# Mixer input path: RMS norm moved behind the projections, rotary pairs exchanged by a partition shuffle, head reordered in both layers

A Trainium2 kernel in Tile, reviewed for correctness before it was run.

## The reference

~~~python
import jax, jax.numpy as jnp
from jax import lax
import numpy as np
D_MODEL = 1024
BATCH = 1
SEQ = 512
DEPTH = 2
N_HEADS = 8
N_KV_HEADS = 2
HEAD_DIM = 64
ATTN_WIDTH = N_HEADS * HEAD_DIM
KV_WIDTH = N_KV_HEADS * HEAD_DIM
WINDOW = 128
BLOCK = 128
ROPE_DIM = HEAD_DIM // 4
ROPE_THETA = 500000.0
CONV_WIDTH = D_MODEL - ATTN_WIDTH
CONV_K = 3
MIX_WIDTH = ATTN_WIDTH + CONV_WIDTH
IN_WIDTH = ATTN_WIDTH + 2 * KV_WIDTH + 3 * CONV_WIDTH
SPLITS = (ATTN_WIDTH, ATTN_WIDTH + KV_WIDTH, ATTN_WIDTH + 2 * KV_WIDTH,
          ATTN_WIDTH + 2 * KV_WIDTH + CONV_WIDTH, ATTN_WIDTH + 2 * KV_WIDTH + 2 * CONV_WIDTH)
N_EXPERT_GROUPS = 4
EXPERTS_PER_GROUP = 8
N_EXPERTS = N_EXPERT_GROUPS * EXPERTS_PER_GROUP
TOP_K = 2
D_EXPERT = 512
MOE_BLOCK = 256
EPS = 1e-6
NEG_INF = -1e30
kernel_name = "hymba_style_hybrid_encoder"
def rmsnorm(x, g):
    xf = x.astype(jnp.float32)
    y = xf * lax.rsqrt(jnp.mean(xf * xf, axis=-1, keepdims=True) + EPS)
    return (y * g.astype(jnp.float32)).astype(x.dtype)
def rope_tables(seq):
    pos = jnp.arange(seq, dtype=jnp.float32)
    inv_freq = ROPE_THETA ** (-jnp.arange(0, ROPE_DIM, 2, dtype=jnp.float32) / ROPE_DIM)
    ang = pos[:, None] * inv_freq[None, :]
    return jnp.cos(ang)[:, None, :], jnp.sin(ang)[:, None, :]
def partial_rope(x, cos, sin):
    half = ROPE_DIM // 2
    xf = x.astype(jnp.float32)
    x1, x2, rest = xf[..., :half], xf[..., half:ROPE_DIM], xf[..., ROPE_DIM:]
    out = jnp.concatenate([x1 * cos - x2 * sin, x2 * cos + x1 * sin, rest], axis=-1)
    return out.astype(x.dtype)
def windowed_gqa_with_sink(q, k, v, sink):
    b, s = q.shape[0], q.shape[1]
    nb = s // BLOCK
    grp = N_HEADS // N_KV_HEADS
    qb = q.reshape(b, nb, BLOCK, N_KV_HEADS, grp, HEAD_DIM)
    def band(t):
        tp = jnp.pad(t, ((0, 0), (BLOCK, BLOCK), (0, 0), (0, 0)))
        tp = tp.reshape(b, nb + 2, BLOCK, N_KV_HEADS, HEAD_DIM)
        return jnp.concatenate([tp[:, :-2], tp[:, 1:-1], tp[:, 2:]], axis=2)
    kb, vb = band(k), band(v)
    scores = jnp.einsum('bnqhgd,bnkhd->bnhgqk', qb, kb,
                        preferred_element_type=jnp.float32) * (HEAD_DIM ** -0.5)
    qi = jnp.arange(BLOCK)[:, None]
    kj = jnp.arange(3 * BLOCK)[None, :]
    k_pos = (jnp.arange(nb)[:, None, None] - 1) * BLOCK + kj
    mask = (jnp.abs(kj - BLOCK - qi) <= WINDOW) & (k_pos >= 0) & (k_pos < s)
    scores = jnp.where(mask[None, :, None, None], scores, NEG_INF)
    sink_col = jnp.broadcast_to(
        sink.astype(jnp.float32).reshape(N_KV_HEADS, grp)[None, None, :, :, None, None],
        scores.shape[:-1] + (1,))
    probs = jax.nn.softmax(jnp.concatenate([scores, sink_col], axis=-1), axis=-1)[..., :-1]
    out = jnp.einsum('bnhgqk,bnkhd->bnqhgd', probs.astype(v.dtype), vb)
    return out.reshape(b, s, ATTN_WIDTH)
def centred_short_conv(u, w):
    up = jnp.pad(u, ((0, 0), (1, 1), (0, 0)))
    return up[:, :-2] * w[0] + up[:, 1:-1] * w[1] + up[:, 2:] * w[2]
def hybrid_mixer(h, w_in, sink, conv_w, g_attn, g_conv, w_out, cos, sin):
    b, s, _ = h.shape
    proj = h @ w_in
    q, k, v, gate_b, gate_c, u = jnp.split(proj, SPLITS, axis=-1)
    q = partial_rope(q.reshape(b, s, N_HEADS, HEAD_DIM), cos, sin)
    k = partial_rope(k.reshape(b, s, N_KV_HEADS, HEAD_DIM), cos, sin)
    v = v.reshape(b, s, N_KV_HEADS, HEAD_DIM)
    y_attn = windowed_gqa_with_sink(q, k, v, sink)
    y_conv = gate_b * centred_short_conv(gate_c * u, conv_w)
    y = jnp.concatenate([rmsnorm(y_attn, g_attn), rmsnorm(y_conv, g_conv)], axis=-1)
    return y @ w_out
def hierarchical_moe(h, w_rg, b_rg, w_re, b_re, w_gate, w_up, w_down):
    b, s, d = h.shape
    t = b * s
    xf = h.reshape(t, d)
    group_logits = (xf @ w_rg).astype(jnp.float32) + b_rg.astype(jnp.float32)
    group_prob = jax.nn.softmax(group_logits, axis=-1)
    grp = jnp.argmax(group_logits, axis=-1)
    p_grp = jnp.take_along_axis(group_prob, grp[:, None], axis=-1)
    expert_logits = ((xf @ w_re).astype(jnp.float32) + b_re.astype(jnp.float32)
                     ).reshape(t, N_EXPERT_GROUPS, EXPERTS_PER_GROUP)
    in_group = jnp.take_along_axis(expert_logits, grp[:, None, None], axis=1)[:, 0]
    top_logit, top_local = lax.top_k(in_group, TOP_K)
    gates = p_grp * jax.nn.softmax(top_logit, axis=-1)
    experts = grp[:, None] * EXPERTS_PER_GROUP + top_local
    a = t * TOP_K
    flat_e = experts.reshape(a)
    flat_tok = jnp.arange(a, dtype=jnp.int32) // TOP_K
    flat_g = gates.reshape(a)
    order = jnp.argsort(flat_e)
    e_sorted, tok_sorted, g_sorted = flat_e[order], flat_tok[order], flat_g[order]
    counts = jnp.bincount(flat_e, length=N_EXPERTS)
    starts = jnp.cumsum(counts) - counts
    padded = (counts + MOE_BLOCK - 1) // MOE_BLOCK * MOE_BLOCK
    padded_end = jnp.cumsum(padded)
    dest = (padded_end - padded)[e_sorted] + jnp.arange(a) - starts[e_sorted]
    n_blocks = -(-a // MOE_BLOCK) + N_EXPERTS
    cap = n_blocks * MOE_BLOCK
    slot_tok = jnp.zeros((cap,), jnp.int32).at[dest].set(tok_sorted)
    block_expert = jnp.minimum(
        jnp.searchsorted(padded_end, jnp.arange(n_blocks) * MOE_BLOCK, side='right'),
        N_EXPERTS - 1)
    x_slots = xf[slot_tok].reshape(n_blocks, MOE_BLOCK, d)
    def expert_block(args):
        xb, e = args
        return (jax.nn.silu(xb @ w_gate[e]) * (xb @ w_up[e])) @ w_down[e]
    y_slots = lax.map(expert_block, (x_slots, block_expert)).reshape(cap, d)
    y_assign = y_slots[dest] * g_sorted[:, None].astype(h.dtype)
    y = jax.ops.segment_sum(y_assign, tok_sorted, num_segments=t)
    return y.reshape(b, s, d)
def setup_inputs(seed: int = 0) -> dict:
    key = jax.random.key(seed)
    ks = jax.random.split(key, 17)
    f32 = jnp.float32
    nrm = lambda k, shape, scale: jax.random.normal(k, shape, f32) * scale
    res_scale = (2.0 * DEPTH) ** -0.5
    return {
        "x": nrm(ks[0], (BATCH, SEQ, D_MODEL), 1.0),
        "norm_mix": 1.0 + nrm(ks[1], (DEPTH, D_MODEL), 0.02),
        "w_in": nrm(ks[2], (DEPTH, D_MODEL, IN_WIDTH), D_MODEL ** -0.5),
        "attn_sink": nrm(ks[3], (DEPTH, N_HEADS), 0.5),
        "conv_w": nrm(ks[4], (DEPTH, CONV_K, CONV_WIDTH), CONV_K ** -0.5),
        "norm_attn_out": 1.0 + nrm(ks[5], (DEPTH, ATTN_WIDTH), 0.02),
        "norm_conv_out": 1.0 + nrm(ks[6], (DEPTH, CONV_WIDTH), 0.02),
        "w_out": nrm(ks[7], (DEPTH, MIX_WIDTH, D_MODEL), MIX_WIDTH ** -0.5 * res_scale),
        "norm_ffn": 1.0 + nrm(ks[8], (DEPTH, D_MODEL), 0.02),
        "w_router_group": nrm(ks[9], (DEPTH, D_MODEL, N_EXPERT_GROUPS), D_MODEL ** -0.5),
        "b_router_group": nrm(ks[10], (DEPTH, N_EXPERT_GROUPS), 0.01),
        "w_router_expert": nrm(ks[11], (DEPTH, D_MODEL, N_EXPERTS), D_MODEL ** -0.5),
        "b_router_expert": nrm(ks[12], (DEPTH, N_EXPERTS), 0.01),
        "w_expert_gate": nrm(ks[13], (DEPTH, N_EXPERTS, D_MODEL, D_EXPERT), D_MODEL ** -0.5),
        "w_expert_up": nrm(ks[14], (DEPTH, N_EXPERTS, D_MODEL, D_EXPERT), D_MODEL ** -0.5),
        "w_expert_down": nrm(ks[15], (DEPTH, N_EXPERTS, D_EXPERT, D_MODEL), D_EXPERT ** -0.5 * res_scale),
        "norm_final": 1.0 + nrm(ks[16], (D_MODEL,), 0.02),
    }
def reference(x, norm_mix, w_in, attn_sink, conv_w, norm_attn_out, norm_conv_out, w_out,
              norm_ffn, w_router_group, b_router_group, w_router_expert, b_router_expert,
              w_expert_gate, w_expert_up, w_expert_down, norm_final):
    cos, sin = rope_tables(x.shape[1])
    for l in range(DEPTH):
        x = x + hybrid_mixer(rmsnorm(x, norm_mix[l]), w_in[l], attn_sink[l], conv_w[l],
                             norm_attn_out[l], norm_conv_out[l], w_out[l], cos, sin)
        x = x + hierarchical_moe(rmsnorm(x, norm_ffn[l]), w_router_group[l], b_router_group[l],
                                 w_router_expert[l], b_router_expert[l], w_expert_gate[l],
                                 w_expert_up[l], w_expert_down[l])
    return rmsnorm(x, norm_final)
_drawn_inputs = setup_inputs
def setup_inputs(seed=0):
    import zlib
    import numpy as np
    out = dict(_drawn_inputs(seed))
    spreads = {}
    factors = {'attn_sink': 8.0,
     'norm_attn_out': 3.4,
     'norm_conv_out': 3.776,
     'norm_ffn': 2.805,
     'b_router_group': 5.68,
     'b_router_expert': 5.755,
     'norm_final': 2.864}
    for name, (base, spread) in spreads.items():
        noise = np.random.default_rng([zlib.crc32(name.encode()), seed]).standard_normal(out[name].shape)
        drawn = base * np.exp(spread * noise) if base else spread * noise
        out[name] = __import__('jax').numpy.asarray(drawn.astype(out[name].dtype))
    for name, factor in factors.items():
        out[name] = (out[name] * factor).astype(out[name].dtype)
    return out
~~~

## The kernel before

This version passed the check below.

Parts that the change does not touch are left out, as marked.

~~~python
from contextlib import ExitStack
import numpy as np
import concourse.bass as bass
import concourse.tile as tile
from concourse import mybir
from concourse._compat import with_exitstack
F32 = mybir.dt.float32
F32R = mybir.dt.float32r
BF16 = mybir.dt.bfloat16
I32 = mybir.dt.int32
AF = mybir.ActivationFunctionType
OP = mybir.AluOpType
AX = mybir.AxisListType
P = 128
D = 1024
S = 512
NT = S // P
ND = D // P
DEPTH = 2
H = 8
HD = 64
E = 32
G = 4
EG = 8
DE = 512
NEG = -1e30
EPS = 1e-6
ROPE = 16
HALF = 8
FAR = 65536.0
STATIC = 4
BLOCKS = [
    [(0, 64), (1, 64)],
    [(2, 64), (3, 64)],
    [(19, 32), (20, 32), (21, 32), (22, 32)],
    [(8, 64), (9, 64)],
    [(5, 96), (29, 32)],
    [(16, 64), (23, 32), (24, 32)],
    [(10, 64), (11, 64)],
    [(17, 64), (25, 32), (26, 32)],
# ... lines 41 to 47 left out
NBLK = len(BLOCKS)
RANK, BASE, SLOTS, OFF, FIRST = [], [], [], [], []
for _b, _blk in enumerate(BLOCKS):
    FIRST.append(len(RANK))
    _o = 0
    for _r, _c in _blk:
        RANK.append(_r)
        BASE.append(_b * P + _o)
        SLOTS.append(_c)
        OFF.append(_o)
        _o += _c
    assert _o == P
assert sorted(RANK) == list(range(E)) and min(SLOTS) == 32 and RANK[:STATIC] == list(range(STATIC))
GROUPS = [(0, 1), (2,), (3, 4), (5, 6), (7, 8), (9, 10), (11, 12), (13,)]
GROUP_OF = {b: j for j, g in enumerate(GROUPS) for b in g}
WHOLE = 3
SUMS = {3: [0], 4: [1, 2], 5: [3, 4]}
MAXB = 32
NROW = 3 + 2 * E
def tiles_of(off, n):
    out = []
    while n:
        w = 128 if n >= 128 else 64 if n >= 64 else 32
        out.append((off, w))
        off, n = off + w, n - w
    return out
_cols = {}
_n = 0
for _name, _w in (("id", P), ("tri", P), ("iota", S), ("tok", NT), ("base", 1), ("slots", 1), ("order", 1), ("below", E + 1),
                  ("force", E), ("first", E), ("rev", G), ("rank", 4), ("sel", 2 + E)):
    _cols[_name] = (_n, _n + _w)
    _n += _w
C_N = _n
M_N = 2 * S + 3 * P + P
def shape_constants():
    c = np.zeros((P, C_N), np.float32)
    def put(name, v):
        a, b = _cols[name]
        c[:len(v), a:b] = v
    ones = np.ones((P, 1), np.float32)
    put("id", np.eye(P))
    put("tri", np.arange(P)[:, None] < np.arange(P)[None, :])
    put("iota", ones * np.arange(S)[None, :])
# ... lines 91 to 107 left out
    c[:E, a + 2] = SLOTS
    m = np.zeros((P, M_N), np.float32)
    pos = np.arange(S, dtype=np.float32)
    inv = np.float32(500000.0) ** (-np.arange(0, ROPE, 2, dtype=np.float32) / np.float32(ROPE))
    ang = pos[:, None] * inv[None, :].astype(np.float32)
    cos, sin = np.cos(ang).astype(np.float32), np.sin(ang).astype(np.float32)
    m[:, :S] = 1.0
    for b in (0, HD):
        for d in range(HALF):
            m[b + d, 2 * S + 3 * P + b + d + HALF] = 1.0
            m[b + d + HALF, 2 * S + 3 * P + b + d] = -1.0
            for r in (b + d, b + d + HALF):
                m[r, :S] = cos[:, d]
                m[r, S:2 * S] = sin[:, d]
    qi, kj = np.arange(P)[:, None], np.arange(3 * P)[None, :]
    m[:, 2 * S:2 * S + 3 * P] = np.where(np.abs(kj - P - qi) <= P, 0.0, NEG)
    return np.concatenate([c, m], axis=1)
OSPLIT = [(kh, n, kk) for kh in (1, 0) for n in range(2) for kk in range(2)]
STEP = "P P K P S s T0 e T1 t1 n P R t0 w P P V v P P"
LATE = 1
PIN_MOE = NBLK
PINNED = "TG"
HEAD = "c0 c1 c2 n0 n1 t0 n2 w0 t1 t2 c3 a0 n3 w1 t3 a1 b0 b1"
HEAD1 = "c0 c1 c2 n0 x0 n1 t0 w0 x1 c3 n2 t1 w1 n3 a0 t2 a1 t3 b0 b1"
AHEAD = [2, 3]
BANKS = [["DF", "AA", "CC", "DF"], ["DF", "AA", "BB", "CC"]]
R_ATT, R_CNV, R_W, R_F, R_L = 0, 4, 8, 20, 28
N4 = 42
N2 = 6
KEEP_MIX, KEEP_OUT, KEEP_ROUTE, KEEP_FIRST, KEEP_SECOND, KEEP_PARTS, KEEP_LATE, KEEP_MOE = 28, 27, 5, 6, 8, 18, 20, 15
class Engine:
    def __init__(self, tc, engine):
        self.tc, self.engine, self.pinned = tc, engine, False
    def __getattr__(self, name):
        fn = getattr(self.engine, name)
        return (lambda *args, **kw: self.tc.keep_in_program_order(fn(*args, **kw))) if self.pinned else fn
@with_exitstack
def trunk(ctx, tc, x_d, norm_mix, w_in, attn_sink, conv_w, norm_attn_out, norm_conv_out, w_out,
          norm_ffn, w_rg, b_rg, w_re, b_re, w_gate, w_up, w_down, norm_final, consts, out, overflow=True):
    nc = tc.nc
    V, A, T, GP = (Engine(tc, e) for e in (nc.vector, nc.scalar, nc.tensor, nc.gpsimd))
    ctx.enter_context(tc.manual_schedule(engines={mybir.EngineType.SP}))
    fix = ctx.enter_context(tc.tile_pool(name="fix", bufs=1))
    t4p = ctx.enter_context(tc.tile_pool(name="t4", bufs=N4))
    t2p = ctx.enter_context(tc.tile_pool(name="t2", bufs=N2))
    smp = ctx.enter_context(tc.tile_pool(name="sm", bufs=1))
    psp = ctx.enter_context(tc.tile_pool(name="ps", bufs=2, space=bass.MemoryType.PSUM))
    def t4(shape, dt=F32):
        return t4p.tile(list(shape), dt, name="t4", tag="t4")
    def t2(shape, dt=F32):
        return t2p.tile(list(shape), dt, name="t2", tag="t2")
    def ps(tag, shape=(P, 512)):
        return psp.tile(list(shape), F32, name=tag, tag=tag, bufs=1 if tag in "DF" else 2)
    def small(name, shape, dt=F32, bufs=1):
        return smp.tile(list(shape), dt, name=name, tag=name, bufs=bufs)
    def f(ap):
        return ap.bitcast(F32)
    todo = []
    live = {}
    mem = {"held": 0, "keep": KEEP_MIX, "routed": -1, "experts": False}
    expert_of = {}
    def rows(w, n):
        return w.rearrange("(k p) c -> p k c", p=P)
    def load(key, shape, src, gate=-1):
        todo.append((key, shape, src, gate))
    FT = [("k", 4), ("v", 5), (("q", 0), 0)]
    for c in range(4):
        FT += [(("u", c), 14 + c), (("c", c), 10 + c), (("b", c), 6 + c)]
        if c < 3:
            FT.append((("q", c + 1), c + 1))
    for l in range(DEPTH):
        load(("gm", l), (P, D), norm_mix[l][None, :].broadcast_to([P, D]))
        for n, (_, c) in enumerate(FT):
            load(("in", l, n), (P, ND, P), rows(w_in[l][:, c * P:(c + 1) * P], ND))
            if n == 0:
                load(("rope", l), (P, 2, S), consts[:, C_N:C_N + 2 * S].rearrange("p (a b) -> p a b", a=2))
                load(("mask", l), (P, 4 * P), consts[:, C_N + 2 * S:C_N + M_N])
        for kh in (1, 0):
            for n in range(2):
                for kk in range(2):
                    k0 = kh * 512 + kk * 256
                    load(("out", l, kh, n, kk), (P, 2, 512), rows(w_out[l][k0:k0 + 256, n * 512:(n + 1) * 512], 2))
        for blk in range(NBLK):
            os = range(FIRST[blk], FIRST[blk] + len(BLOCKS[blk]))
            part = [(kq, nm, w, o) for kq in range(4) for nm, w in (("g", w_gate), ("u", w_up)) for o in os]
            if blk:
                part.sort(key=lambda p: p[3] >= STATIC)
            for kq, nm, w, o in part:
                load((nm, l, o, kq), (P, 2, DE), (w, l, o, kq * 256, kq * 256 + 256), l if o >= STATIC else -1)
            for kq in range(4):
                for o in os:
                    load(("d", l, o, kq), (P, D), (w_down, l, o, kq * P, kq * P + P), l if o >= STATIC else -1)
    load(("gz",), (P, D), norm_final[None, :].broadcast_to([P, D]))
    todo.reverse()
    def expert(l, o):
        if (l, o) not in expert_of:
            expert_of[l, o] = nc.values_load(
                perm[l][o:o + 1, 0:1], engines=[mybir.EngineType.SP], min_val=0, max_val=E - 1,
                skip_runtime_bounds_check_because="a permutation of the experts' numbers")
        return expert_of[l, o]
    perm = {}
    def room(key):
        return max(mem["keep"], KEEP_MIX) if key[0] in ("gm", "in", "rope", "mask", "out") and mem["experts"] else mem["keep"]
    def pump(most=10 ** 6):
        while most and todo and mem["held"] < N4 - room(todo[-1][0]) and todo[-1][3] <= mem["routed"]:
            key, shape, src, _ = todo.pop()
            if isinstance(src, tuple):
                w, l, o, k0, k1 = src
                if o < STATIC:
                    src = w[l, o][k0:k1]
                else:
                    src = w[l][bass.ds(expert(l, o), 1), k0:k1, :].rearrange("o p f -> (o p) f")
                if len(shape) == 3:
                    src = src.rearrange("(p i) c -> p i c", i=2)
            t = t4(shape)
            nc.sync.dma_start(t, src)
            live[key] = t
            mem["held"] += 1
            most -= 1
    def keep(n):
        mem["keep"] = n
        pump()
    def done(key):
        del live[key]
        mem["held"] -= 1
        pump()
    x = fix.tile([P, NT, D], F32, name="x")
    cst = fix.tile([P, C_N], F32, name="cst")
    npar = DEPTH * R_L
    par = t2([npar, P])
    sink = fix.tile([P, DEPTH, H], F32, name="sink")
    rb = fix.tile([P, DEPTH, G + E], F32, name="rb")
    wr = fix.tile([P, DEPTH, ND, G + E], F32, name="wr")
    def load_x(t):
        nc.sync.dma_start(x[:, t], x_d[0, t * P:(t + 1) * P, :])
    load_x(0)
    pump(1)
    nc.sync.dma_start(cst[:, :P], consts[:, :P])
    for t in range(1, NT):
        load_x(t)
    pump(6)
    nc.sync.dma_start(cst[:, P:], consts[:, P:C_N])
    gf = fix.tile([P, DEPTH, ND], F32, name="gf")
    for l in range(DEPTH):
        nc.sync.dma_start(gf[:, l].rearrange("p (c i) -> p c i", i=2), norm_ffn[l].rearrange("(c p i) -> p c i", p=P, i=2))
        b = l * R_L
        for src, o, n in ((norm_attn_out, R_ATT, 4), (norm_conv_out, R_CNV, 4), (norm_ffn, R_F, ND)):
            nc.sync.dma_start(par[b + o:b + o + n, :], src[l].rearrange("(r p) -> r p", p=P))
        nc.sync.dma_start(par[b + R_W:b + R_W + 12, :], conv_w[l].rearrange("t (r p) -> (t r) p", p=P))
    nc.sync.dma_start(sink, attn_sink[None].broadcast_to([P, DEPTH, H]))
    pump(6)
    nc.sync.dma_start(rb[:, :, :G], b_rg[None].broadcast_to([P, DEPTH, G]))
    nc.sync.dma_start(rb[:, :, G:], b_re[None].broadcast_to([P, DEPTH, E]))
    for l in range(DEPTH):
        nc.sync.dma_start(wr[:, l, :, :G], w_rg[l].rearrange("(k p) e -> p k e", p=P))
        nc.sync.dma_start(wr[:, l, :, G:], w_re[l].rearrange("(k p) e -> p k e", p=P))
    pump()
    def C(name):
        a, b = _cols[name]
        return cst[:, a:b]
    ident, iota = C("id"), C("iota")
    onesf = fix.tile([P, 1], F32, name="onesf")
    V.memset(onesf, 1.0 / 512)
    mhalf = fix.tile([P, 4], F32, name="mhalf")
    V.memset(mhalf, -0.5)
    onesb = fix.tile([P, P], BF16, name="onesb")
    V.memset(onesb, 1.0)
    manyb = fix.tile([P, E], BF16, name="manyb")
    V.memset(manyb, float(E))
    trib = fix.tile([P, P], BF16, name="trib")
    prm = fix.tile([P, npar], F32, name="prm")
    tr = fix.tile([P, NT, 2], F32, name="tr")
    def pin(*engines):
        for e in (V, A, T, GP):
            e.pinned = e in engines
    def late_parameters():
        was = [e for e in (V, A, T, GP) if e.pinned]
        pin(V, T)
        V.tensor_copy(trib, C("tri"))
        V.tensor_copy(tr[:, :, 0], C("tok"))
        pp = ps("F", (P, P))
        T.transpose(pp[:, :npar], par, ident[:npar, :npar])
        V.tensor_copy(prm, pp[:, :npar])
        pin(*was)
    def router_weights():
        for l in range(DEPTH):
            was = [e for e in (V, A, T, GP) if e.pinned]
            pin(V, *was)
            V.tensor_tensor(wr[:, l], wr[:, l], prm[:, l * R_L + R_F:l * R_L + R_F + ND, None].to_broadcast([P, ND, G + E]),
                            op=OP.mult)
            pin(*was)
    def transpose4(dst, srcs):
        for n, s in enumerate(srcs):
            T.transpose(dst[:, n * P:(n + 1) * P], s, ident)
    def rstd_of(mean, o, engine=GP):
        engine.tensor_scalar(o, mean, EPS, None, op0=OP.add)
        GP.tensor_tensor(o, o, mhalf[:, :o.shape[1]], op=OP.pow)
        return o
    def row_rstd(t, o=None):
        ss = small("ss", [P, 1], bufs=4)
        junk = t2([P, D], BF16)
        A.activation(junk, x[:, t], AF.Square, scale=D ** -0.5, accum_out=ss)
        return rstd_of(ss, small("rstd", [P, 1], bufs=8) if o is None else o)
    def halves_rstd(p):
        ss = small("ssh", [P, 2], bufs=4)
        for n in range(2):
            A.activation(t2([P, 512], BF16), p[n], AF.Square, scale=D ** -0.5, accum_out=ss[:, n:n + 1])
        o = small("rstd", [P, 1], bufs=8)
        GP.tensor_scalar(o, ss[:, 0:1], ss[:, 1:2], EPS, op0=OP.add, op1=OP.add)
        GP.tensor_tensor(o, o, mhalf[:, 0:1], op=OP.pow)
        return o
    def split(src, scale, hi, lo, engine=V):
        if scale is None:
            A.activation(hi, src, AF.Copy)
            engine.tensor_sub(lo, src, f(hi))
        else:
            A.activation(hi, src, AF.Copy, scale=scale)
            V.scalar_tensor_tensor(lo, src, scale, f(hi), op0=OP.mult, op1=OP.subtract)
    def chunk(t, k):
        c = k // 2
        return x[:, t, c * 256:(c + 1) * 256].rearrange("p (q i) -> p i q", i=2)[:, k % 2]
    wsp = {}
    def wsplit(l, n):
        hi, lo = t4([P, ND, P], F32R), t4([P, ND, P], F32R)
        split(live["in", l, n], None, hi, lo, GP if n < 2 else V)
        wsp[n] = (hi, lo)
        done(("in", l, n))
    def mixer(l, before):
        b0 = l * R_L
        g_att, g_cnv = prm[:, b0 + R_ATT:b0 + R_ATT + 4], prm[:, b0 + R_CNV:b0 + R_CNV + 4]
        cw = prm[:, b0 + R_W:b0 + R_W + 12].rearrange("p (t c) -> p t c", t=3)
        hhi, hlo = ([t4([P, 2, S], F32R) for _ in range(ND // 2)] for _ in range(2))
        pin(V, A, T)
        rs, hs, xq = {}, {}, {}
        def proj(n, p, k0, k1, s=slice(0, S)):
            hi, lo = wsp[n]
            for k in range(k0, k1):
                a, b = hhi[k // 2][:, k % 2, s], hlo[k // 2][:, k % 2, s]
                T.matmul(p[:, s], hi[:, k], a, start=k == 0, stop=False)
                T.matmul(p[:, s], hi[:, k], b, start=False, stop=False)
                T.matmul(p[:, s], lo[:, k], a, start=False, stop=k == ND - 1)
        pp = {}
        def stage(what, t):
            if what == "c":
                xq[t] = before(t)
                rs[t] = halves_rstd(xq[t]) if xq[t] else row_rstd(t)
            elif what == "x":
                for n in range(2):
                    if xq[t]:
                        A.activation(x[:, t, n * 512:(n + 1) * 512], xq[t][n], AF.Copy)
            elif what == "n" and xq[t]:
                hs[t] = t4([P, D])
                for n in range(2):
                    s = slice(n * 512, (n + 1) * 512)
                    V.scalar_tensor_tensor(hs[t][:, s], xq[t][n], rs[t][:, 0:1], live["gm", l][:, s], op0=OP.mult, op1=OP.mult)
            elif what == "n":
                hs[t] = t4([P, D])
                V.scalar_tensor_tensor(hs[t], x[:, t], rs[t][:, 0:1], live["gm", l], op0=OP.mult, op1=OP.mult)
            elif what == "w":
                wsplit(l, t)
            elif what in "ab":
                if t not in pp:
                    pp[t] = ps("A")
                s = what == "b"
                proj(t, pp[t], 0, ND, slice(s * 256, s * 256 + 256))
            else:
                h = hs.pop(t)
                for kh in range(2):
                    p = ps("B")
                    transpose4(p, [h[:, (kh * 4 + k) * P:(kh * 4 + k + 1) * P] for k in range(4)])
                    p = p.rearrange("p (k t) -> p k t", k=4)
                    for i in range(2):
                        split(p[:, 2 * i:2 * i + 2], None, *(m[kh * 2 + i][:, :, t * P:(t + 1) * P] for m in (hhi, hlo)))
        for what in (HEAD, HEAD1)[l].split():
            stage(what[0], int(what[1]))
        done(("gm", l))
        pin()
        rope, mask = live["rope", l], live["mask", l]
        cos, sin, rot = rope[:, 0], rope[:, 1], mask[:, 3 * P:4 * P]
        st, q = {}, {}
        k2, kl = (t4([P, 2, S], F32R) for _ in range(2))
        v2 = t4([P, NT, 2, 2, HD], F32R)
        yc = [t4([P, 2, S]) for _ in range(2)]
        ya = [t4([P, 2, S]) for _ in range(2)]
        SM, PT, Y = {}, {}, {}
        def half(n):
            return slice(n * HD, (n + 1) * HD)
        pend = []
        def flush():
            while pend:
                pend.pop(0)()
        def roped(p, scale, use):
            a, b = t2([P, S]), t2([P, S])
            A.activation(a, p, AF.Copy, scale=scale)
            def rest():
                w = ps("A")
                T.matmul(w, rot, a, start=True, stop=True)
                GP.tensor_mul(a, a, cos)
                V.tensor_mul(b, w, sin)
                V.tensor_add(a, a, b)
                use(a)
            pend.append(rest)
        def take_k(a):
            for g in range(2):
                r, o = half(g), half(1 - g)
                A.activation(k2[r, g], a[r], AF.Copy)
                V.tensor_sub(kl[r, g], a[r], f(k2[r, g]))
                GP.tensor_copy(k2[o, g], f(k2[r, g]))
                GP.tensor_copy(kl[o, g], f(kl[r, g]))
        def take_q(j, a):
            q[j] = t4([P, 2, S], F32R)
            for hf in range(2):
                r, o = half(hf), half(1 - hf)
                A.activation(q[j][r, hf], a[r], AF.Copy)
                V.tensor_sub(q[j][o, hf], a[r], f(q[j][r, hf]))
        def take_v(a):
            w = ps("A")
            transpose4(w, [a[:, t * P:(t + 1) * P] for t in range(NT)])
            w = w.rearrange("p (t g c) -> p t g c", t=NT, g=2)
            split(w, None, v2[:, :, :, 0], v2[:, :, :, 1])
        def take(what, p):
            if what == "k":
                roped(p, 1.0, take_k)
            elif what == "v":
                a = t2([P, S])
                A.activation(a, p, AF.Copy)
                pend.append(lambda: take_v(a))
            elif what[0] == "q":
                roped(p, HD ** -0.5, lambda a: take_q(what[1], a))
            elif what[0] == "u":
                st["u"] = t2([P, S])
                A.activation(st["u"], p, AF.Copy)
            elif what[0] == "c":
                cu = t4([P, S + 2])
                GP.memset(cu[:, 0:1], 0.0)
                GP.memset(cu[:, S + 1:S + 2], 0.0)
                c, v = what[1], st["u"]
                V.tensor_mul(cu[:, 1:S + 1], p, v)
                A.activation(v, cu[:, 1:S + 1], AF.Copy, scale=cw[:, 1, c:c + 1])
                V.scalar_tensor_tensor(v, cu[:, 0:S], cw[:, 0, c:c + 1], v, op0=OP.mult, op1=OP.add)
                V.scalar_tensor_tensor(v, cu[:, 2:S + 2], cw[:, 2, c:c + 1], v, op0=OP.mult, op1=OP.add)
            else:
                c = what[1]
                V.tensor_mul(yc[c // 2][:, c % 2], p, st["u"])
                sums("c", c, yc[c // 2][:, c % 2])
        ssp = ps("F", (P, 2, NT))
        sqs = t4([P, 2, S])
        def sums(kind, c, y):
            n = 0 if kind == "c" else 1
            if c == 0:
                A.activation(sqs[:, n], y, AF.Square)
                return
            sq = t2([P, S])
            A.activation(sq, y, AF.Square)
            GP.tensor_add(sqs[:, n], sqs[:, n], sq)
            if c < 3:
                return
            def rest():
                for t in range(NT):
                    T.matmul(ssp[:, n, t:t + 1], sqs[:, n, t * P:(t + 1) * P], onesf, start=n == 0 and t == 0,
                             stop=True, skip_group_check=True)
            pend.append(rest)
        def half_rstd(n):
            if n not in rr_of:
                flush()
                rr_of[n] = rstd_of(ssp[:, n], small("rr", [P, NT], bufs=2), V)
            return rr_of[n]
        def span(i):
            return max(i - 1, 0), min(i + 1, NT - 1)
        def scores(u):
            j, i = u
            k0, k1 = span(i)
            w = (k1 - k0 + 1) * P
            nb = small("nb", [P, 4, 2], bufs=3)
            sm = t4([P, 2, 3 * P])
            sp = []
            for hf in range(2):
                s = ps("C")
                g, qs, ks = j // 2, slice(i * P, (i + 1) * P), slice(k0 * P, (k1 + 1) * P)
                T.matmul(s[:, :w], q[j][:, hf, qs], k2[:, g, ks], start=True, stop=False)
                T.matmul(s[:, :w], q[j][:, hf, qs], kl[:, g, ks], start=False, stop=True)
                sp.append(s)
            SM[u] = (sm, nb, sp)
        def greatest(u):
# ... lines 492 to 495 left out
            for hf in range(2):
                h = 2 * j + hf
                V.tensor_tensor_reduce(sm[:, hf, :w], sp[hf][:, :w], mask[:, m0:m0 + w], 1.0,
                                       sink[:, l, h:h + 1], OP.add, OP.max, nb[:, 0, hf:hf + 1])
            V.tensor_scalar(nb[:, 1], nb[:, 0], -1.0, None, op0=OP.mult)
            V.tensor_add(nb[:, 3], sink[:, l, 2 * j:2 * j + 2], nb[:, 1])
        def exps(u):
# ... lines 503 to 505 left out
            for hf in range(2):
                A.activation(sm[:, hf, :w], sm[:, hf, :w], AF.Exp, bias=nb[:, 1, hf:hf + 1],
                             accum_out=nb[:, 2, hf:hf + 1])
            A.activation(nb[:, 3], nb[:, 3], AF.Exp)
        def normalise(u):
# ... lines 511 to 524 left out
        def turned(u, hf):
            k0, k1 = span(u[1])
            n = k1 - k0 + 1
            split(PT[u][2][hf][:, :n * P], None, *(m[:, hf, :n * P] for m in PT[u][:2]))
            if hf:
                del SM[u]
        def values(u):
            j, i = u
            k0, k1 = span(i)
            hi, lo, _ = PT.pop(u)
            y, g = ps("D", (P, 2, P)), j // 2
            Y[u] = y
            for b in range(k1 - k0 + 1):
                c = slice(b * P, (b + 1) * P)
                T.matmul(y, v2[:, k0 + b, g].rearrange("p a c -> p (a c)"), hi[:, :, c], start=b == 0, stop=False,
                         skip_group_check=True)
                T.matmul(y[:HD], v2[:, k0 + b, g, 0], lo[:, :, c], start=False, stop=b == k1 - k0, skip_group_check=True)
        def valued(u):
            j, i = u
            y, s = Y.pop(u), slice(i * P, (i + 1) * P)
            yl = small("yl", [P, P])
            for hf in range(2):
                A.activation(yl[half(hf)], y[HD:, hf], AF.Copy)
                V.tensor_add(ya[j // 2][half(hf), j % 2, s], y[:HD, hf], yl[half(hf)])
            if i == NT - 1:
# ... lines 550 to 554 left out
                units[4 + 4 * j + i] = (j, i)
        def step(n, parts, ahead, before):
            a, b = units.get(n), units.get(n - 1)
            for what in STEP.split():
                m = what[0]
                if m == "P":
                    parts.pop(0)()
                elif m == "K":
                    before()
                elif m == "R":
                    flush()
                elif m == "w":
                    ahead()
                elif m in "Ssen" and a:
                    {"S": scores, "s": greatest, "e": exps, "n": normalise}[m](a)
                elif m in "Tt" and b:
                    {"T": turn, "t": turned}[m](b, int(what[1]))
                elif m in "Vv" and b:
                    {"V": values, "v": valued}[m](b)
        wo, rr_of, yhi, ylo = {}, {}, {}, {}
        def ysplit(kh, c):
            n = c // 2
            if c % 2 == 0:
                yhi[kh, n], ylo[kh, n] = (t4([P, 2, S], F32R) for _ in range(2))
            y, g = ((ya, g_att), (yc, g_cnv))[kh]
            split(y[n][:, c % 2], g[:, c:c + 1], yhi[kh, n][:, c % 2], ylo[kh, n][:, c % 2])
        def osplit(kh, n, kk):
            hi, lo = t4([P, 2, S], F32R), t4([P, 2, S], F32R)
            split(live["out", l, kh, n, kk], None, hi, lo, GP)
            wo[kh, n, kk] = (hi, lo)
            done(("out", l, kh, n, kk))
        nf = len(FT)
        PINS = [dict(T=T, V=V, A=A, G=GP)[c] for c in PINNED]
# ... lines 588 to 590 left out
        for n in range(nf):
            p = pp[n] if n in pp else ps("A")
            def ahead():
                if n + 2 < nf:
                    pin(*(PINS if n >= 2 else [V, A, T]))
                    wsplit(l, n + 2)
                    pin(*PINS)
                else:
                    osplit(*OSPLIT[n + 2 - nf])
                if l == 0 and n == 2:
                    late_parameters()
                if l == 0 and n == 10:
                    router_weights()
            def part(k):
                if n not in pp:
                    proj(n, p, k, k + 1)
                if n == nf - 1 and k > 4:
                    ysplit(1, k - 5)
            step(n, [lambda k=k: part(k) for k in range(ND)], ahead, last)
            def last(n=n, p=p):
                take(FT[n][0], p)
                del wsp[n]
        done(("rope", l))
        keep(KEEP_OUT)
        last()
        ysplit(1, 3)
        def out_part(kh, n, t, rr):
            p = ps("A")
            s = slice(t * P, (t + 1) * P)
            def part(k0, k1):
                for k in range(k0, k1):
                    hi, lo = wo[kh, n, k // 2]
                    yh, yl = (m[kh, k // 2][:, k % 2, s] for m in (yhi, ylo))
                    T.matmul(p, yh, hi[:, k % 2], start=k == 0, stop=False)
                    T.matmul(p, yh, lo[:, k % 2], start=False, stop=False)
                    T.matmul(p, yl, hi[:, k % 2], start=False, stop=k == 3)
                if k1 == 4:
                    xs = x[:, t, n * 512:(n + 1) * 512]
                    V.scalar_tensor_tensor(xs, p, rr()[:, t:t + 1], xs, op0=OP.mult, op1=OP.add)
            return part
        def out_group(*a):
            out_part(*a)(0, 4)
        groups = [(1, n, t) for n in range(2) for t in range(NT)]
        for n in range(nf, nf + 4):
            parts = []
            for _ in range(2):
                part = out_part(*groups.pop(0), lambda: half_rstd(0))
                parts += [lambda k=k, part=part: part(k, k + 1) for k in range(4)]
            step(n, parts, lambda: osplit(*OSPLIT[n + 2 - nf]), lambda: ysplit(0, n - nf) if n < nf + 3 else None)
        done(("mask", l))
        pin()
        ysplit(0, 3)
# ... lines 643 to 648 left out
        for t in range(e):
            out_group(0, 0, t, ra)
            if t:
# ... lines 652 to 656 left out
                rt.ranks(t - 1)
                for kh in range(2 if t - 1 < e - 2 else 0):
                    rt.gather(t - 1, kh)
            out_group(0, 1, t, ra)
            rt.mean(t)
        pin(T, A, GP)
        part = out_part(0, 0, e, ra)
        part(0, 2)
# ... lines 665 to 667 left out
        part(2, 4)
        pin(T, A, GP, V)
        for kh in range(2):
            rt.logits(e - 1, kh)
# ... lines 672 to 681 left out
        rt.taken(e, 1, V)
        keep(KEEP_ROUTE)
        rt.logits(e, 0)
        rt.ranks(e - 1)
# ... lines 686 to 689 left out
        rt.ranks(e)
        counts(rt.st)
        rt.gather(e - 1, 1)
        for kh in range(2):
            rt.gather(e, kh)
        return rt.st
    def router(l):
        L = small("L", [P, NT, G + E])
        v = small("rv", [P, 24, NT])
        w32 = t4([P, 7, NT, E])
        me, oh1, oh2, wk, ge, rks, gt = (w32[:, n] for n in range(7))
        ab = small("ab", [P, NT, E], BF16)
        m8 = small("m8", [P, NT, 8])
        i8 = small("i8", [P, NT, 8], mybir.dt.uint32)
        rev, io32 = C("rev"), iota[:, :E]
        n0 = len(BLOCKS[0])
        far = small("far", [P, NT, n0])
        oh = t4([P, NT, P])
        rk = ps("D", (P, NT, E))
        xp, xt, lg, pg = {}, {}, [], {}
        ss2 = small("ss2", [P, 2])
        class rt:
            def mean(t, n=None):
                if n is None:
                    row_rstd(t, tr[:, t, 1:2])
                    return
                junk = t2([P, 512], BF16)
                A.activation(junk, x[:, t, n * 512:(n + 1) * 512], AF.Square, scale=D ** -0.5, accum_out=ss2[:, n:n + 1])
                if n:
                    o = tr[:, t, 1:2]
                    GP.tensor_scalar(o, ss2[:, 0:1], ss2[:, 1:2], EPS, op0=OP.add, op1=OP.add)
                    GP.tensor_tensor(o, o, mhalf[:, 0:1], op=OP.pow)
            def turn(t, kh):
                p = ps("B")
                transpose4(p, [x[:, t, (kh * 4 + k) * P:(kh * 4 + k + 1) * P] for k in range(4)])
                xp[t, kh] = p
            def taken(t, kh, engine=A):
                xt[t, kh] = t2([P, 4, P])
                p = xp.pop((t, kh)).rearrange("p (k t) -> p k t", k=4)
                if engine is A:
                    A.activation(xt[t, kh], p, AF.Copy)
                else:
                    V.tensor_copy(xt[t, kh], p)
            def logits(t, kh):
                if not lg:
                    lg.append(ps("C", (P, NT, G + E)))
                w = xt.pop((t, kh))
                for k in range(4):
                    T.matmul(lg[0][:, t], w[:, k], wr[:, l, kh * 4 + k], start=t == 0 and kh == 0 and k == 0,
                             stop=kh == 1 and k == 3, skip_group_check=True)
            def choose(t):
                V.scalar_tensor_tensor(L[:, t], lg[0][:, t], tr[:, t, 1:2], rb[:, l], op0=OP.mult, op1=OP.add)
                w = small("w4", [P, 2, G], bufs=2)
                V.tensor_reduce(v[:, 0, t:t + 1], L[:, t, :G], axis=AX.X, op=OP.max)
                V.scalar_tensor_tensor(w[:, 0], L[:, t, :G], v[:, 0, t:t + 1], rev, op0=OP.is_ge, op1=OP.mult)
                V.tensor_reduce(v[:, 3, t:t + 1], w[:, 0], axis=AX.X, op=OP.max)
                V.tensor_scalar(w[:, 1], rev, v[:, 3, t:t + 1], 1.0, op0=OP.is_equal, op1=OP.subtract)
                V.scalar_tensor_tensor(me[:, t].rearrange("p (g e) -> p g e", g=G),
                                       w[:, 1, :, None].to_broadcast([P, G, EG]), -NEG,
                                       L[:, t, G:].rearrange("p (g e) -> p g e", g=G), op0=OP.mult, op1=OP.add)
                V.max(m8[:, t], me[:, t])
                V.max_index(i8[:, t], m8[:, t], me[:, t])
                V.tensor_scalar(oh1[:, t], io32, i8[:, t, 0:1], None, op0=OP.is_equal)
# ... lines 753 to 886 left out
    def spill(l, q, et, nblk):
# ... lines 888 to 893 left out
        with tc.If(nblk > 0), tc.For_i(0, nblk, 1):
# ... lines 895 to 969 left out
            V.tensor_scalar(jc, jc, 1.0, None, op0=OP.add)
    def moe(l, before):
        hg, tg, yy, ohq = {}, {}, {}, {}
        g_ffn = gf[:, l]
        st = {}
        def onehot(j):
# ... lines 976 to 983 left out
            ohq[j] = oh
        def gather1(b, c0, c1):
            if c0 == 0:
                hg[b] = t4([P, ND, P])
# ... lines 988 to 1122 left out
        def first():
# ... lines 1124 to 1126 left out
            slots(0)
        def both(*what):
            return lambda: [fn() for fn in what]
        def all_parts():
# ... lines 1131 to 1195 left out
_INS = ["x", "norm_mix", "w_in", "attn_sink", "conv_w", "norm_attn_out", "norm_conv_out", "w_out", "norm_ffn",
        "w_router_group", "b_router_group", "w_router_expert", "b_router_expert", "w_expert_gate", "w_expert_up",
        "w_expert_down", "norm_final"]
_OUTS = [((1, S, D), "float32")]
def build(shapes, **kw):
# ... lines 1201 to 1203 left out
    for name in _INS + ["consts"]:
        args.append(nc.dram_tensor(f"in_{name}_dram", shapes[f"in_{name}_dram"], F32, kind="ExternalInput").ap())
    for i, (shape, dtype) in enumerate(_OUTS):
        args.append(nc.dram_tensor(f"out_{i}_dram", shape, mybir.dt.from_np(np.dtype(dtype)), kind="ExternalOutput").ap())
# ... lines 1208 to 1218 left out
~~~

## The change

The mixer no longer normalises x before projecting it. Raw x is transposed, multiplied by the channel gain `gx` during the hi/lo split and projected, while each token's rstd is computed alongside and applied later: in the rope tables for q and k, in the split of v, as its square in u, and in the statistic of the convolution's output norm. The rotation matmul becomes a 32-lane `stream_shuffle` with signed sines. The broadcast gain tile and the normalised copies of x go away, so the PE can start projecting earlier.

~~~diff
--- before.py
+++ after.py
@@ -27,8 +27,9 @@
 EPS = 1e-6
 ROPE = 16
 HALF = 8
 FAR = 65536.0
+PAIRS = [r + HALF if r < HALF else r - HALF if r < ROPE else r for r in range(32)]
 STATIC = 4
 BLOCKS = [
     [(0, 64), (1, 64)],
     [(2, 64), (3, 64)],
@@ -77,9 +78,9 @@
                   ("force", E), ("first", E), ("rev", G), ("rank", 4), ("sel", 2 + E)):
     _cols[_name] = (_n, _n + _w)
     _n += _w
 C_N = _n
-M_N = 2 * S + 3 * P + P
+M_N = 2 * S + 3 * P
 def shape_constants():
     c = np.zeros((P, C_N), np.float32)
     def put(name, v):
         a, b = _cols[name]
@@ -113,23 +114,24 @@
     cos, sin = np.cos(ang).astype(np.float32), np.sin(ang).astype(np.float32)
     m[:, :S] = 1.0
     for b in (0, HD):
         for d in range(HALF):
-            m[b + d, 2 * S + 3 * P + b + d + HALF] = 1.0
-            m[b + d + HALF, 2 * S + 3 * P + b + d] = -1.0
-            for r in (b + d, b + d + HALF):
+            for r, sign in ((b + d, -1.0), (b + d + HALF, 1.0)):
                 m[r, :S] = cos[:, d]
-                m[r, S:2 * S] = sin[:, d]
+                m[r, S:2 * S] = sign * sin[:, d]
     qi, kj = np.arange(P)[:, None], np.arange(3 * P)[None, :]
     m[:, 2 * S:2 * S + 3 * P] = np.where(np.abs(kj - P - qi) <= P, 0.0, NEG)
     return np.concatenate([c, m], axis=1)
 OSPLIT = [(kh, n, kk) for kh in (1, 0) for n in range(2) for kk in range(2)]
 STEP = "P P K P S s T0 e T1 t1 n P R t0 w P P V v P P"
 LATE = 1
 PIN_MOE = NBLK
 PINNED = "TG"
-HEAD = "c0 c1 c2 n0 n1 t0 n2 w0 t1 t2 c3 a0 n3 w1 t3 a1 b0 b1"
-HEAD1 = "c0 c1 c2 n0 x0 n1 t0 w0 x1 c3 n2 t1 w1 n3 a0 t2 a1 t3 b0 b1"
+HEAD = ("T00 T01 T02 T03 T10 H00 T11 H01 T12 w0 H02 T13 H03 P00 T20 T30 H10 T21 T31 H11 T22 T32 H12 T23 T33 H13 w1 "
+        "P01 c0 c1 c2 c3 P10 P11")
+HEAD1 = ("f0 f1 f2 w0 T00 T10 H00 T01 T11 H01 f3 T02 T12 H02 T03 T13 H03 w1 P00 T20 T30 H10 T21 T31 H11 P10 "
+         "T22 T32 H12 T23 T33 H13 c0 c1 c2 c3 P01 P11")
+TURNS = ["BBCCDFBB", "BBBBCCBB"]
 AHEAD = [2, 3]
 BANKS = [["DF", "AA", "CC", "DF"], ["DF", "AA", "BB", "CC"]]
 R_ATT, R_CNV, R_W, R_F, R_L = 0, 4, 8, 20, 28
 N4 = 42
@@ -175,14 +177,13 @@
         FT += [(("u", c), 14 + c), (("c", c), 10 + c), (("b", c), 6 + c)]
         if c < 3:
             FT.append((("q", c + 1), c + 1))
     for l in range(DEPTH):
-        load(("gm", l), (P, D), norm_mix[l][None, :].broadcast_to([P, D]))
         for n, (_, c) in enumerate(FT):
             load(("in", l, n), (P, ND, P), rows(w_in[l][:, c * P:(c + 1) * P], ND))
-            if n == 0:
+            if n == 1:
                 load(("rope", l), (P, 2, S), consts[:, C_N:C_N + 2 * S].rearrange("p (a b) -> p a b", a=2))
-                load(("mask", l), (P, 4 * P), consts[:, C_N + 2 * S:C_N + M_N])
+                load(("mask", l), (P, 2 * S), consts[:, C_N + 2 * S:C_N + M_N])
         for kh in (1, 0):
             for n in range(2):
                 for kk in range(2):
                     k0 = kh * 512 + kk * 256
@@ -206,9 +207,9 @@
                 skip_runtime_bounds_check_because="a permutation of the experts' numbers")
         return expert_of[l, o]
     perm = {}
     def room(key):
-        return max(mem["keep"], KEEP_MIX) if key[0] in ("gm", "in", "rope", "mask", "out") and mem["experts"] else mem["keep"]
+        return max(mem["keep"], KEEP_MIX) if key[0] in ("in", "rope", "mask", "out") and mem["experts"] else mem["keep"]
     def pump(most=10 ** 6):
         while most and todo and mem["held"] < N4 - room(todo[-1][0]) and todo[-1][3] <= mem["routed"]:
             key, shape, src, _ = todo.pop()
             if isinstance(src, tuple):
@@ -219,9 +220,9 @@
                     src = w[l][bass.ds(expert(l, o), 1), k0:k1, :].rearrange("o p f -> (o p) f")
                 if len(shape) == 3:
                     src = src.rearrange("(p i) c -> p i c", i=2)
             t = t4(shape)
-            nc.sync.dma_start(t, src)
+            nc.sync.dma_start(t[:, S:S + 3 * P] if key[0] == "mask" else t, src)
             live[key] = t
             mem["held"] += 1
             most -= 1
     def keep(n):
@@ -232,26 +233,29 @@
         mem["held"] -= 1
         pump()
     x = fix.tile([P, NT, D], F32, name="x")
     cst = fix.tile([P, C_N], F32, name="cst")
-    npar = DEPTH * R_L
+    nmix = DEPTH * ND
+    npar = nmix + DEPTH * R_L
     par = t2([npar, P])
     sink = fix.tile([P, DEPTH, H], F32, name="sink")
     rb = fix.tile([P, DEPTH, G + E], F32, name="rb")
     wr = fix.tile([P, DEPTH, ND, G + E], F32, name="wr")
     def load_x(t):
         nc.sync.dma_start(x[:, t], x_d[0, t * P:(t + 1) * P, :])
     load_x(0)
+    nc.sync.dma_start(cst[:, :P], consts[:, :P])
+    nc.sync.dma_start(par[:nmix, :], norm_mix.rearrange("l (r p) -> (l r) p", p=P))
+    load_x(1)
     pump(1)
-    nc.sync.dma_start(cst[:, :P], consts[:, :P])
-    for t in range(1, NT):
+    for t in range(2, NT):
         load_x(t)
-    pump(6)
+    pump(5)
     nc.sync.dma_start(cst[:, P:], consts[:, P:C_N])
     gf = fix.tile([P, DEPTH, ND], F32, name="gf")
     for l in range(DEPTH):
         nc.sync.dma_start(gf[:, l].rearrange("p (c i) -> p c i", i=2), norm_ffn[l].rearrange("(c p i) -> p c i", p=P, i=2))
-        b = l * R_L
+        b = nmix + l * R_L
         for src, o, n in ((norm_attn_out, R_ATT, 4), (norm_conv_out, R_CNV, 4), (norm_ffn, R_F, ND)):
             nc.sync.dma_start(par[b + o:b + o + n, :], src[l].rearrange("(r p) -> r p", p=P))
         nc.sync.dma_start(par[b + R_W:b + R_W + 12, :], conv_w[l].rearrange("t (r p) -> (t r) p", p=P))
     nc.sync.dma_start(sink, attn_sink[None].broadcast_to([P, DEPTH, H]))
@@ -265,8 +269,9 @@
     def C(name):
         a, b = _cols[name]
         return cst[:, a:b]
     ident, iota = C("id"), C("iota")
+    gx = fix.tile([P, DEPTH, ND], F32, name="gx")
     onesf = fix.tile([P, 1], F32, name="onesf")
     V.memset(onesf, 1.0 / 512)
     mhalf = fix.tile([P, 4], F32, name="mhalf")
     V.memset(mhalf, -0.5)
@@ -288,13 +293,17 @@
         pp = ps("F", (P, P))
         T.transpose(pp[:, :npar], par, ident[:npar, :npar])
         V.tensor_copy(prm, pp[:, :npar])
         pin(*was)
+    def mixer_norms():
+        pp = ps("F", (P, P))
+        T.transpose(pp[:, :nmix], par[:nmix], ident[:nmix, :nmix])
+        V.tensor_copy(gx.rearrange("p l k -> p (l k)"), pp[:, :nmix])
     def router_weights():
         for l in range(DEPTH):
             was = [e for e in (V, A, T, GP) if e.pinned]
             pin(V, *was)
-            V.tensor_tensor(wr[:, l], wr[:, l], prm[:, l * R_L + R_F:l * R_L + R_F + ND, None].to_broadcast([P, ND, G + E]),
+            V.tensor_tensor(wr[:, l], wr[:, l], prm[:, nmix + l * R_L + R_F:nmix + l * R_L + R_F + ND, None].to_broadcast([P, ND, G + E]),
                             op=OP.mult)
             pin(*was)
     def transpose4(dst, srcs):
         for n, s in enumerate(srcs):
@@ -328,63 +337,62 @@
         return x[:, t, c * 256:(c + 1) * 256].rearrange("p (q i) -> p i q", i=2)[:, k % 2]
     wsp = {}
     def wsplit(l, n):
         hi, lo = t4([P, ND, P], F32R), t4([P, ND, P], F32R)
-        split(live["in", l, n], None, hi, lo, GP if n < 2 else V)
+        split(live["in", l, n], None, hi, lo, GP if n < 2 and n + l else V)
         wsp[n] = (hi, lo)
         done(("in", l, n))
     def mixer(l, before):
-        b0 = l * R_L
+        b0 = nmix + l * R_L
         g_att, g_cnv = prm[:, b0 + R_ATT:b0 + R_ATT + 4], prm[:, b0 + R_CNV:b0 + R_CNV + 4]
         cw = prm[:, b0 + R_W:b0 + R_W + 12].rearrange("p (t c) -> p t c", t=3)
         hhi, hlo = ([t4([P, 2, S], F32R) for _ in range(ND // 2)] for _ in range(2))
         pin(V, A, T)
-        rs, hs, xq = {}, {}, {}
         def proj(n, p, k0, k1, s=slice(0, S)):
             hi, lo = wsp[n]
             for k in range(k0, k1):
                 a, b = hhi[k // 2][:, k % 2, s], hlo[k // 2][:, k % 2, s]
                 T.matmul(p[:, s], hi[:, k], a, start=k == 0, stop=False)
                 T.matmul(p[:, s], hi[:, k], b, start=False, stop=False)
                 T.matmul(p[:, s], lo[:, k], a, start=False, stop=k == ND - 1)
-        pp = {}
-        def stage(what, t):
-            if what == "c":
-                xq[t] = before(t)
-                rs[t] = halves_rstd(xq[t]) if xq[t] else row_rstd(t)
-            elif what == "x":
-                for n in range(2):
-                    if xq[t]:
-                        A.activation(x[:, t, n * 512:(n + 1) * 512], xq[t][n], AF.Copy)
-            elif what == "n" and xq[t]:
-                hs[t] = t4([P, D])
-                for n in range(2):
-                    s = slice(n * 512, (n + 1) * 512)
-                    V.scalar_tensor_tensor(hs[t][:, s], xq[t][n], rs[t][:, 0:1], live["gm", l][:, s], op0=OP.mult, op1=OP.mult)
-            elif what == "n":
-                hs[t] = t4([P, D])
-                V.scalar_tensor_tensor(hs[t], x[:, t], rs[t][:, 0:1], live["gm", l], op0=OP.mult, op1=OP.mult)
+        pp, hp = {}, {}
+        rsv = small("rsv", [P, 3, NT])
+        tags = list(TURNS[l])
+        def stage(what, a, b):
+            if what == "f":
+                p = before(a)
+                if p:
+                    A.activation(x[:, a, :512], p[0], AF.Copy)
+                    V.tensor_copy(x[:, a, 512:], p[1])
+            elif what == "T":
+                key = a // 2, b
+                if key not in hp:
+                    hp[key] = ps(tags.pop(0), (P, 2, 2 * P))
+                for i in range(2):
+                    T.transpose(hp[key][:, i, a % 2 * P:(a % 2 + 1) * P], x[:, a, (2 * b + i) * P:(2 * b + i + 1) * P], ident)
+            elif what == "H":
+                p, s = hp.pop((a, b)), slice(a * 2 * P, (a + 1) * 2 * P)
+                for i in range(2):
+                    split(p[:, i], gx[:, l, 2 * b + i:2 * b + i + 1], hhi[b][:, i, s], hlo[b][:, i, s])
             elif what == "w":
-                wsplit(l, t)
-            elif what in "ab":
-                if t not in pp:
-                    pp[t] = ps("A")
-                s = what == "b"
-                proj(t, pp[t], 0, ND, slice(s * 256, s * 256 + 256))
+                wsplit(l, a)
+            elif what == "P":
+                if a not in pp:
+                    pp[a] = ps("A")
+                proj(a, pp[a], 0, ND, slice(b * 256, b * 256 + 256))
             else:
-                h = hs.pop(t)
-                for kh in range(2):
-                    p = ps("B")
-                    transpose4(p, [h[:, (kh * 4 + k) * P:(kh * 4 + k + 1) * P] for k in range(4)])
-                    p = p.rearrange("p (k t) -> p k t", k=4)
-                    for i in range(2):
-                        split(p[:, 2 * i:2 * i + 2], None, *(m[kh * 2 + i][:, :, t * P:(t + 1) * P] for m in (hhi, hlo)))
+                A.activation(t2([P, D], BF16), x[:, a], AF.Square, scale=D ** -0.5, accum_out=rsv[:, 0, a:a + 1])
+                if a == NT - 1:
+                    rstd_of(rsv[:, 0], rsv[:, 1])
+                    GP.tensor_mul(rsv[:, 2], rsv[:, 1], rsv[:, 1])
+        if l == 0:
+            mixer_norms()
         for what in (HEAD, HEAD1)[l].split():
-            stage(what[0], int(what[1]))
-        done(("gm", l))
+            stage(what[0], int(what[1]), int((what + "0")[2]))
         pin()
-        rope, mask = live["rope", l], live["mask", l]
-        cos, sin, rot = rope[:, 0], rope[:, 1], mask[:, 3 * P:4 * P]
+        rope, mask = live["rope", l], live["mask", l][:, S:S + 3 * P]
+        sq_row = live["mask", l][:, :S]
+        cos, sin = rope[:, 0], rope[:, 1]
         st, q = {}, {}
         k2, kl = (t4([P, 2, S], F32R) for _ in range(2))
         v2 = t4([P, NT, 2, 2, HD], F32R)
         yc = [t4([P, 2, S]) for _ in range(2)]
@@ -395,16 +403,24 @@
         pend = []
         def flush():
             while pend:
                 pend.pop(0)()
+        def normed():
+            w = ps("C")
+            for t in range(NT):
+                T.matmul(w[:, t * P:(t + 1) * P], rsv[:, 1, t:t + 1].to_broadcast([P, P]), ident, start=t == 0,
+                         stop=t == NT - 1, skip_group_check=True)
+            V.tensor_mul(cos, cos, w)
+            V.tensor_mul(sin, sin, w)
+            A.activation(sq_row, w, AF.Square)
+        pend.append(normed)
         def roped(p, scale, use):
             a, b = t2([P, S]), t2([P, S])
             A.activation(a, p, AF.Copy, scale=scale)
             def rest():
-                w = ps("A")
-                T.matmul(w, rot, a, start=True, stop=True)
+                V.stream_shuffle(b, a, PAIRS)
                 GP.tensor_mul(a, a, cos)
-                V.tensor_mul(b, w, sin)
+                V.tensor_mul(b, b, sin)
                 V.tensor_add(a, a, b)
                 use(a)
             pend.append(rest)
         def take_k(a):
@@ -423,9 +439,10 @@
         def take_v(a):
             w = ps("A")
             transpose4(w, [a[:, t * P:(t + 1) * P] for t in range(NT)])
             w = w.rearrange("p (t g c) -> p t g c", t=NT, g=2)
-            split(w, None, v2[:, :, :, 0], v2[:, :, :, 1])
+            for t in range(NT):
+                split(w[:, t], rsv[:, 1, t:t + 1], v2[:, t, :, 0], v2[:, t, :, 1])
         def take(what, p):
             if what == "k":
                 roped(p, 1.0, take_k)
             elif what == "v":
@@ -435,9 +452,9 @@
             elif what[0] == "q":
                 roped(p, HD ** -0.5, lambda a: take_q(what[1], a))
             elif what[0] == "u":
                 st["u"] = t2([P, S])
-                A.activation(st["u"], p, AF.Copy)
+                V.tensor_mul(st["u"], p, sq_row)
             elif what[0] == "c":
                 cu = t4([P, S + 2])
                 GP.memset(cu[:, 0:1], 0.0)
                 GP.memset(cu[:, S + 1:S + 2], 0.0)
@@ -469,9 +486,16 @@
             pend.append(rest)
         def half_rstd(n):
             if n not in rr_of:
                 flush()
-                rr_of[n] = rstd_of(ssp[:, n], small("rr", [P, NT], bufs=2), V)
+                o = small("rr", [P, NT], bufs=2)
+                if n:
+                    rstd_of(ssp[:, n], o, V)
+                else:
+                    V.tensor_mul(o, ssp[:, n], rsv[:, 2])
+                    rstd_of(o, o, V)
+                    V.tensor_mul(o, o, rsv[:, 1])
+                rr_of[n] = o
             return rr_of[n]
         def span(i):
             return max(i - 1, 0), min(i + 1, NT - 1)
         def scores(u):
@@ -560,9 +584,9 @@
                 if m == "P":
                     parts.pop(0)()
                 elif m == "K":
                     before()
-                elif m == "R":
+                elif m == "R" and n != 1:
                     flush()
                 elif m == "w":
                     ahead()
                 elif m in "Ssen" and a:
~~~

## The check

The check is the build for the chip, then a run in the instruction-level simulator with its race detector on. The run must end, and the outputs must be finite and agree with the reference within bounds. The ways it can end:

A. it passes
B. a data race: two accesses to the same memory (SBUF, PSUM or DRAM) that nothing orders, a PSUM bank conflict among them
C. a semaphore race: a wait that different increments can meet, or an increment or clear that is not ordered with a wait and can change what the wait sees
D. deadlock or hang: instructions wait on each other for ever, whether the build finds the cycle, the simulator stops, or the run times out
E. NaN or inf turns up in an output or on the way
F. wrong values: finite, but they differ from the reference by more than the check allows
G. a read of memory that was never written or still holds another tile's data, or an access out of bounds
H. the build refuses the kernel: no space, an operand or instruction that the hardware rules do not allow, or a check of the builder such as low-precision accumulation
I. the chip stops the program with an error

## The review, before the run

**Algebra.** Projections are now raw, so each token's r must come back exactly once per factor.
- q and k: `V.tensor_mul(cos, cos, w)` and the same for sin scale every column. Non-rotary rows hold cos = 1 and sin = 0, so they also receive r.
- v: after the transpose the token is the partition, and `split(w[:, t], rsv[:, 1, t:t+1], ...)` gives r. `w[:, t]` and `v2[:, t, :, 0]` are both [P, 2, 64].
- Convolution: u is multiplied by r² and c stays raw, so the taps see (cr)(ur) at each neighbour's own token. The missing r of gate b is handled in `half_rstd(0)`: the mean times r², plus EPS, to the power -0.5, times r. `sums` gives "c" index 0, which matches.

**Shuffle.** `PAIRS` swaps 0–7 with 8–15 in every group of 32. Heads start at partitions 0 and 64. Groups 1 and 3 are swapped too, but sin is 0 there. The table has −sin on the lower half and +sin on the upper, as the reference needs. The permutation is its own inverse, so its direction is irrelevant. GP's in-place `tensor_mul(a, a, cos)` follows the shuffle's read of `a` as a tracked dependency.

**`normed`.** The stationary operand is r[k] in every column and the moving one is the identity, so row m, column n is r[n]. Only t = 0 has start. The Trainium skill's PSUM page says this clears the whole bank's bits, so the other three column ranges overwrite. `valued` already reads a range whose matmuls never carry stop. V and A both read this bank; the existing `split` loops create the same overlap, and Tile serialises it.

**PSUM slots.**
- Layer 0: F goes from `mixer_norms` to pair (1,1), then `late_parameters`, then `ssp`. D holds pair (1,0), long before `values`. The last two B pairs follow H00 and H01.
- Each H comes after both of its T's, and P00 comes after H00–H03 and w0.
- Layer 1: f0 empties D/F before f3. f1 empties A/A before P00. f2 precedes the C pairs at T20 and T21.
- Skipping the flush at n = 1 defers k to step 2. `take_v` takes the A bank that the v projection freed at K, and p3 takes it after the v split. The rope step no longer needs A.

**SBUF slots.** t2 peaks at `par`, k.a, v.a and k.b, with at most q.a and q.b more, against N2 = 6. In t4 the held count is still bounded by N4 − keep. The `hs` copies are gone, and before f3 only four hhi/hlo tiles and two w0 tiles exist, where eight plus `hs` stood before. `gx`, `rsv` and the wider `prm` add about 176 bytes per partition. The left-out allocations hide the exact margin.

**Initialised reads.** The mask DMA fills columns 512–895 and A fills 0–511; 896–1023 are never read. `par` has 72 rows: 16 of gains plus two sets of 28, all loaded. `b0` and `router_weights` both carry the new `nmix` offset. `rsv[:, 0]` is complete before `rstd_of`.

**Load order.** in0 is first and in1 second, so w0 and w1 find their tiles. rope and mask follow and are live before `live["rope", l]`. The x copy in "f" precedes the transposes. Old HEAD1 copied only x0 and x1, so tiles 2 and 3 must already be updated inside `before`; `if p` covers both cases.

**Numerics.** The hi/lo split keeps its relative precision on unnormalised x. The scalings add about one fp32 rounding each, which is small even for the router's choices.

**Least trust:** `normed` and the shuffle. One uses a zero-step stationary operand and the other a builder call that no shown code has used. The Trainium skill's VectorE page lists STREAM_SHUFFLE for fp32 in SBUF, and nothing in the notes forbids a zero step along the free dimension.

Chances: A 0.81, B 0.02, C 0.01, D 0.04, E 0.01, F 0.04, G 0.01, H 0.05, I 0.01.

Forecast: A

## The result

The version passed the check. It also gave the right result on a Trainium2 chip.

## Why

No run with a part left out is shown. The two passes say that the whole version gives the right result on the tested input; the reasons below come from the code.

**The deferred rstd.** Each token's r returns once per factor.
- q and k get it from `V.tensor_mul(cos, cos, w)` and its sin twin. Non-rotary rows of `cos` hold 1, so they are scaled too.
- v gets it from `split(w[:, t], rsv[:, 1, t:t + 1], ...)`, where the token is the partition.
- u gets r² from `V.tensor_mul(st["u"], p, sq_row)`, before the taps mix neighbouring tokens.
- Gate b stays raw, so `yc` equals the true value divided by r. `V.tensor_mul(o, ssp[:, n], rsv[:, 2])` restores the true mean before EPS is added, and the last `V.tensor_mul(o, o, rsv[:, 1])` restores the value.

Scaling the convolution output by r² instead of u would give the two outer taps the centre token's factor instead of their own (not run).

**In-place tables.** `normed` overwrites `cos` and `sin`. This is safe because `load(("rope", l), ...)` stands inside `for l in range(DEPTH)`, so each layer scales a fresh copy. One table shared by both layers would carry layer 0's r into layer 1 (not run).

**Order of `normed`.** It is appended to `pend` before any projection is taken, and the flush at n = 0 runs it. The k projection is taken at step 1; the guard `n != 1` leaves its `rest` to the flush of step 2. The first `u` is taken at step 4. Both therefore come after the scaled tables and `sq_row` in code order, and the tile dependencies order the engines.

**Channel gain.** `norm_mix.rearrange("l (r p) -> (l r) p", p=P)` followed by the transpose puts channel r·128 + p in `gx[p, l, r]`. The x transposes take columns `(2 * b + i) * P`, the split uses `gx[:, l, 2 * b + i:2 * b + i + 1]`, and `rows` lays the weights out as `(k p) c`. All three number the chunks alike.

**Shuffle.** `PAIRS` exchanges lanes 0–7 with 8–15 of each 32. The sine table holds −sin below and +sin above, so `b` becomes, apart from rounding, the rotation term that the removed matmul and the unsigned table made, with r now carried by the table. Lanes swapped in the groups starting at 32 and 96 meet sin = 0. Without the new signs the lower half would be rotated the wrong way (not run).

**PSUM.** In layer 0 the tag F serves `mixer_norms`, then pair (1,1), then `late_parameters`, then `ssp`; the earlier use is read out before the next write. D serves pair (1,0). The third and fourth B tiles, at T22 and T23, follow H00 and H01. C serves two pairs, then `normed`, then the scores. In `normed` only t = 0 starts a group, and the four column ranges are disjoint, so each is overwritten. With no start at all, a range could be added to old data (not run). Each `P` stage finishes all eight k before another half of that bank starts.

**Memory.** The mask tile grew to 1024 columns, 4 KiB, which is no wider than the `(P, ND, P)` tiles of the same tag. The DMA fills columns 512–895, the Square activation 0–511, and nothing reads the rest.

**Not settled.** The evidence does not give the numerical margin, the slack in the slots behind the left-out lines, or whether `n != 1` serves correctness or only the schedule.

## On a chip

The chip run was right, so the partition shuffle and the zero-step stationary operand are shown to work on hardware for this input. The Trainium skill's PSUM page says that two engines on one bank and quadrant at once raise an error and corrupt data, which matters here because V and A both read the `normed` bank. The check's race detector counts unordered accesses of that kind, PSUM bank conflicts among them, and reported none; the correct chip run agrees with it.

## The review in hindsight

The forecast was right. The step that decided it was the algebra: it followed r through q, k, v, u and the convolution statistic, and saw that gate b's missing factor is repaired in `half_rstd(0)`. The PSUM walk by tag addressed the risk of a deadlock over slots, and the column count of the mask tile closed the uninitialised read.

Two gaps remain. The review says the non-rotary rows of the tables "also receive r" but never asks whether that in-place scaling happens once per table; the line `load(("rope", l), ...)` inside the layer loop answers it. It also never traces which channel lands in which column of `gx`, although a mismatch there would give finite wrong values; the `norm_mix.rearrange` line, the indices in stages "T" and "H" and the layout in `rows` settle it. Neither gap changed the outcome.

## What to carry to other kernels

When a normalisation is moved behind a linear step, write down the power of the scale that each product or square carries, and find the line that restores it, in a norm's statistic before EPS is added. When a constant table becomes a buffer scaled in place, check that it is loaded anew for each layer. When a matrix is replaced by a lane permutation, check that its signs moved into the table and that lanes swapped needlessly are multiplied by zero.
